# A change to a kernel

A Trainium2 kernel in raw Bass. Each change is traced through the code before it is run; then its result is given, and at the end why.

## The inputs

From the reference program:

~~~python
D_MODEL = 1024
BATCH = 1
SEQ = 256
DEPTH = 2
DEC_BATCH = 8
DEC_SEQ = 1
PAST_LEN = 2048
PAGE_SIZE = 128
N_MIXERS = 2
N_RET_LAYERS = (DEPTH + 1) // 2
N_GLA_LAYERS = DEPTH // 2
RET_HEADS = 4
RET_DK = D_MODEL // RET_HEADS
RET_DV = 2 * RET_DK
RET_CHUNK = 64
ROPE_BASE = 10000.0
GLA_HEADS = 4
GLA_DK = D_MODEL // (2 * GLA_HEADS)
GLA_DV = D_MODEL // GLA_HEADS
GLA_RANK = 16
GLA_TAU = 16.0
GLA_CHUNK = 16
N_EXPERTS = 64
TOP_K = 8
N_GROUPS = 8
TOPK_GROUPS = 4
D_EXPERT = D_MODEL // 4
D_SHARED = D_EXPERT
ROUTED_SCALE = 2.5
MOE_BLOCK = 128
EPS = 1e-6
kernel_name = "hybrid_retnet_gla_moe_adaln_step"
_drawn_inputs = setup_inputs
def setup_inputs(seed: int = 0) -> dict:
    key = jax.random.key(seed)
    ks = iter(jax.random.split(key, 40))
    def nrm(shape, scale):
        return jax.random.normal(next(ks), shape, jnp.float32) * scale
    def gain(shape):
        return 1.0 + nrm(shape, 0.02)
    D = D_MODEL
    ret_w = 2 * RET_HEADS * RET_DK + 2 * RET_HEADS * RET_DV
    gla_w = 2 * GLA_HEADS * GLA_DK + 2 * GLA_HEADS * GLA_DV
    return {
        "x_prompt": nrm((BATCH, SEQ, D), 1.0),
        "x_sample": nrm((DEC_BATCH, DEC_SEQ, D), 1.0),
        "state_ret": nrm((N_RET_LAYERS, DEC_BATCH, RET_HEADS, RET_DK, RET_DV), 0.1),
        "state_gla": nrm((N_GLA_LAYERS, DEC_BATCH, GLA_HEADS, GLA_DK, GLA_DV), 0.1),
        "c_prompt": nrm((BATCH, D), 1.0),
        "c_sample": nrm((DEC_BATCH, D), 1.0),
        "ret_w_in": nrm((N_RET_LAYERS, D, ret_w), D ** -0.5),
        "ret_norm_g": gain((N_RET_LAYERS, RET_HEADS * RET_DV)),
        "ret_w_out": nrm((N_RET_LAYERS, RET_HEADS * RET_DV, D), (RET_HEADS * RET_DV) ** -0.5),
        "gla_w_in": nrm((N_GLA_LAYERS, D, gla_w), D ** -0.5),
        "gla_w_a1": nrm((N_GLA_LAYERS, D, GLA_RANK), D ** -0.5),
        "gla_w_a2": nrm((N_GLA_LAYERS, GLA_RANK, GLA_HEADS * GLA_DK), GLA_RANK ** -0.5),
        "gla_b_a": nrm((N_GLA_LAYERS, GLA_HEADS * GLA_DK), 0.1),
        "gla_norm_g": gain((N_GLA_LAYERS, GLA_HEADS * GLA_DV)),
        "gla_w_out": nrm((N_GLA_LAYERS, GLA_HEADS * GLA_DV, D), (GLA_HEADS * GLA_DV) ** -0.5),
        "ada_w": nrm((DEPTH, D, 6 * D), 0.5 * D ** -0.5),
        "ada_b": nrm((DEPTH, 6 * D), 0.02),
        "norm_mix_g": gain((DEPTH, D)),
        "norm_ffn_g": gain((DEPTH, D)),
        "moe_w_router": nrm((DEPTH, D, N_EXPERTS), D ** -0.5),
        "moe_router_bias": nrm((DEPTH, N_EXPERTS), 0.01),
        "moe_w_gate": nrm((DEPTH, N_EXPERTS, D, D_EXPERT), D ** -0.5),
        "moe_w_up": nrm((DEPTH, N_EXPERTS, D, D_EXPERT), D ** -0.5),
        "moe_w_down": nrm((DEPTH, N_EXPERTS, D_EXPERT, D), D_EXPERT ** -0.5),
        "sh_w_gate": nrm((DEPTH, D, D_SHARED), D ** -0.5),
        "sh_w_up": nrm((DEPTH, D, D_SHARED), D ** -0.5),
        "sh_w_down": nrm((DEPTH, D_SHARED, D), D_SHARED ** -0.5),
        "final_norm_g": gain((D,)),
    }
def setup_inputs(seed=0):
    import zlib
    import numpy as np
    out = dict(_drawn_inputs(seed))
    spreads = {}
    factors = {'ret_norm_g': 2.702, 'gla_norm_g': 5.946, 'final_norm_g': 3.088}
    for name, (base, spread) in spreads.items():
        noise = np.random.default_rng([zlib.crc32(name.encode()), seed]).standard_normal(out[name].shape)
        drawn = base * np.exp(spread * noise) if base else spread * noise
        out[name] = __import__('jax').numpy.asarray(drawn.astype(out[name].dtype))
    for name, factor in factors.items():
        out[name] = (out[name] * factor).astype(out[name].dtype)
    return out
~~~

## The kernel

This version passes the check below. Parts that the changes do not touch are left out, as marked.

~~~python
import concourse.bass as bass
import numpy as np
from concourse import mybir
from contextlib import ExitStack
F32 = mybir.dt.float32
BF16 = mybir.dt.bfloat16
I32 = mybir.dt.int32
ALU = mybir.AluOpType
ACT = mybir.ActivationFunctionType
AX = mybir.AxisListType
P = 128
D = 1024
# ... lines 13 to 96 left out
def build(nc, inp, out):
    ctx = ExitStack()
    with ctx:
# ... lines 100 to 113 left out
        k.sem = lambda name: k.mine.append(nc.alloc_semaphore(name=name)) or k.mine[-1]
# ... lines 115 to 131 left out
        k.ps = ctx.enter_context(nc.psum_tensor("ps", [P, 8, 512], F32))
# ... lines 133 to 223 left out
def load_until(k, sp, last):
    while k.issued < min(last, len(k.plan)):
# ... lines 226 to 250 left out
    both = k.scratch[:, k.size - ROUTER:k.size]
# ... lines 252 to 330 left out
        nc.vector.tensor_copy(k.before16[:, :], k.const("before"))
# ... lines 332 to 384 left out
    def __init__(self, k, layer, which, sq, tmp, root, bank, summed=False):
# ... lines 386 to 456 left out
def retention(k):
# ... lines 458 to 496 left out
    first = Setup(k, squares, tmp[:, 0], tmp[:, 1])
# ... lines 498 to 523 left out
    with nc.Block() as block:
        @block.sync
        def _(sp):
            first.sync(sp)
# ... lines 528 to 533 left out
        def _(pe):
# ... lines 535 to 577 left out
            first.tensor(pe)
            pe.wait_ge(first.s_cc, 1)
            products(0)
            pe.wait_ge(first.s_vc, 1)
# ... lines 582 to 584 left out
            pe.wait_ge(first.s_samples, 1)
            for t in range(16):
# ... lines 587 to 598 left out
                project(t, 0, 2 * (t % 2), first.s_h if t == 0 else None)
# ... lines 600 to 753 left out
        def _(v):
# ... lines 755 to 787 left out
            first.vector(v)
# ... lines 789 to 791 left out
            first.modulate_samples(v)
# ... lines 793 to 915 left out
        def _(act):
            def rows_out(g, rows=cond_rows):
# ... lines 918 to 920 left out
                nc.scalar.copy(rows[:, g % 2], k.ps[:, 4, 0:256]).then_inc(s_row, 1)
# ... lines 922 to 929 left out
            first.scalar(act)
            rows_out(0)
            rows_out(1)
            first.modulate(act)
            def samples_out(h):
                act.wait_ge(s_v3t, h + 1)
                nc.scalar.copy(vs[0:COPIES, h * RDV:(h + 1) * RDV], k.ps[0:COPIES, 6, :]).then_inc(s_v3c, 1)
            for t in range(16):
# ... lines 938 to 941 left out
                if 4 <= t < 12:
                    wait_used(k, act, loads[t])
                    for m in range(2):
                        ins = nc.scalar.copy(vo[:, 2 * (t - 4) + m], k.ps[:, 2 * (t % 2) + m, 0:T])
# ... lines 946 to 957 left out
            def values_out(h):
# ... lines 959 to 961 left out
                for j in range(2):
                    ins = nc.scalar.copy(vn[:, h % 2, j, :], k.ps[:, j, :])
# ... lines 964 to 974 left out
            def state_out(h):
                for c, to in enumerate((q_flat, k_flat)):
                    act.wait_ge(s_st, 2 * h + c + 1)
                    nc.scalar.copy(to[:, 2 * h * T:2 * h * T + 512], k.ps[:, 2 + c, :]).then_inc(c_st, 1)
# ... lines 979 to 1037 left out
def gla(k, behind):
# ... lines 1039 to 1118 left out
    with nc.Block() as block:
# ... lines 1120 to 1159 left out
        def _(pe):
            behind.tensor(pe)
            def project(t, m, bank, chunks=range(DC), first=False):
                w = slot(k, loads[t], 256)
                for c in chunks:
                    if first:
# ... lines 1166 to 1255 left out
            for t in range(first_gate):
# ... lines 1257 to 1261 left out
                project(t, 0, 2 * (t % 2), first=t == 0)
# ... lines 1263 to 1543 left out
        def _(act):
# ... lines 1545 to 1553 left out
            def copies(t):
                wait_used(k, act, loads[t])
                for m in range(2):
                    src = k.ps[:, 2 * (t % 2) + m, 0:T]
                    if t < 2:
                        ins = nc.scalar.copy(kk[:, 2 * t + m], src)
                    elif t < 6:
                        ins = nc.scalar.copy(vo[:, 2 * (t - 2) + m], src)
# ... lines 1562 to 1564 left out
            def sample_value_out(h):
                act.wait_ge(s_v3t, h + 1)
                nc.scalar.copy(vs[0:COPIES, h * GDV:(h + 1) * GDV], k.ps[0:COPIES, 6, 0:GDV]).then_inc(s_v3c, 1)
# ... lines 1568 to 1582 left out
            def values_out(h):
# ... lines 1584 to 1586 left out
                nc.scalar.copy(vn[:, h % 2].rearrange("p j n -> p (j n)"), k.ps[:, 4, :]).then_inc(c_v, 1)
# ... lines 1588 to 1607 left out
            nc.scalar.copy(low, k.ps[0:RANK, 5, 0:T]).then_inc(s_lowc, 1)
# ... lines 1609 to 1663 left out
            nc.scalar.copy(cond_rows[:, 1], k.ps[:, GLA_MID_BANK, 0:256]).then_inc(s_row, 1)
            act.wait_ge(s_out, 2 * 2 * NS)
            for c in range(DC):
                act.wait_ge(s_x, c + 1)
                nc.scalar.activation(squares[:, c, :], k.x[:, c, :], ACT.Square).then_inc(s_sq, 1)
                if c == 4:
                    wait_used(k, act, groups[GLA_LATE][-1])
                    nc.scalar.copy(cond_rows[:, 0], k.ps[:, 1, 0:256]).then_inc(s_row, 1)
# ... lines 1672 to 1743 left out
def experts(k, layer):
# ... lines 1745 to 1756 left out
    PAIRS = EPI // 2
    LAST = ROUNDS - 1
    RANKED = NE - EPI
    def tiles(r):
        return {HEAVY: PAIRS + 1, LAST - 1: 1, LAST: 1}.get(r, PAIRS) if isinstance(r, int) else PAIRS
    def light(r):
        return tiles(r) == 1
    def done_tiles(r, late):
        return sum(tiles(q) for q in range(r)) if isinstance(r, int) else PAIRS * r + late
    def own_done(r):
        return sum(min(tiles(q), PAIRS) for q in range(r + 1)) if isinstance(r, int) else PAIRS * r + PAIRS
# ... lines 1768 to 1858 left out
    (s_hot, s_idx, s_idxc, s_gat, g_even, g_odd, s_ht, s_htc, s_own, s_sil, s_hid, s_hidt, s_hidtc, s_dn,
     s_rhi, s_rest, s_mid, s_part, s_scat, s_add, s_count) = (k.sem(f"{tag}_{n}") for n in (
         "one_hot", "rows_listed", "rows_listed_out", "gathered", "gathered_out_even",
         "gathered_out_odd", "slots_first", "slots_first_out", "slot_weight", "silu", "hidden",
# ... lines 1863 to 1907 left out
    def row_numbers(pairs, bank=4, to=rows_at):
# ... lines 1909 to 1999 left out
    def rounds_pool(pool):
# ... lines 2001 to 2011 left out
        for r in range(LAST + 1):
# ... lines 2013 to 2018 left out
            for p in range(tiles(r)):
# ... lines 2020 to 2025 left out
    def list_rows(pe, r, bank=4):
# ... lines 2027 to 2032 left out
        if tiles(r) != PAIRS:
# ... lines 2034 to 2038 left out
    def gather(pe, r, late=0):
        d = done_tiles(r, late)
        pe.wait_ge(s_got, 16 * (d + tiles(r)))
        for q in range(2 * tiles(r)):
            p, b = divmod(q, 2)
            if q >= 2:
                pe.wait_ge(g_odd if b else g_even, d + p)
            for c in range(4):
                d0 = (4 * b + c) * P
                mm = nc.tensor.transpose(k.ps[:, b, c * P:(c + 1) * P], xtok_of(p)[:, d0:d0 + P], ident)
            mm.then_inc(s_gat, 1)
    def spread_slots(pe, p):
        for t in range(TT):
            n = P if t < 2 else NS
            mm = nc.tensor.matmul(k.ps[:, 4 + p, (t + 1) * EW - 6 - n:(t + 1) * EW],
                                  hot[:, t, 2 * p:2 * p + 2, :].rearrange("p e s -> p (e s)"),
                                  eye_w[:, p, t, P - n:EW], start=True, stop=True)
        return mm
    def four_slots_first(pe):
        for t in range(TT):
            n = P if t < 2 else NS
            mm = nc.tensor.matmul(k.ps[:, 4, (t + 1) * EW4 - 12 - n:(t + 1) * EW4], hot4[:, t, :],
                                  eye_w4[:, t, P - n:EW4], start=True, stop=True)
        return mm
    def four_up(p, name, bank, blocks, of=PLACE):
        j = int(name == "moe_w_up")
        for c in range(DC):
            for e, lo in blocks:
                n = place(name, e, of)
                mm = nc.tensor.matmul(k.ps[lo:lo + 32, bank, j * DE:(j + 1) * DE], xg_of(p)[:, c, lo:lo + 32],
                                      slot(k, n, DE)[:, c, :], start=(c == 0), stop=(c == DC - 1))
                if c == DC - 1 and (e, lo + 32) not in blocks:
                    mm.then_inc(k.ring_free[n % RING], 1)
    def four_down(p, blocks, half, of=PLACE):
        for m in range(FC):
            for e, lo in blocks:
                n = place("moe_w_down", e, of)
                mm = nc.tensor.matmul(k.ps[lo:lo + 32, 6 + half, :], hid_t[:, p, m, lo:lo + 32],
                                      slot(k, n, D)[:, m, half * 512:(half + 1) * 512],
                                      start=(m == 0), stop=(m == FC - 1))
                if m == FC - 1 and half == 1 and (e, lo + 32) not in blocks:
                    mm.then_inc(k.ring_free[n % RING], 1)
        if half == 0:
            mm.then_inc(s_dn, 1)
    def wait_light(pe, r, name):
        for e in range(EPI):
            n = place(name, e, LIGHT_PLACE)
            pe.wait_ge(k.ring_full[n % RING], 16 * (r + n // RING + 1))
    def slots_first(pe):
        for p in range(PAIRS):
            mm = spread_slots(pe, p)
        mm.then_inc(s_ht, 1)
    def last_spread(pe, follow):
        d = done_tiles(LAST, 0)
        pe.wait_ge(s_htc, LAST + 1)
        for half in range(2):
            if half:
                wait_light(pe, LAST, "moe_w_down")
                four_down(0, LIGHT_BLOCKS, 1, LIGHT_PLACE)
                if follow:
                    follow(pe, 0)
                    follow(pe, 1)
            pe.wait_ge(s_part, 2 * d + 1 + half)
            for c in range(4 * half, 4 * half + 4):
                pe.wait_ge(s_add, DC * (LAST + 1) + c - 1)
                nc.tensor.matmul(k.ps[:, c % 2, 0:T], last_rows[:, c * P:(c + 1) * P], last_token,
                                 start=True, stop=True).then_inc(s_scat, 1)
                if half and follow:
                    follow(pe, c - 2)
    def spread(pe, r, late=0, n=PAIRS):
        d = done_tiles(r, late)
        pe.wait_ge(s_htc, r + 1)
        for c in range(DC):
            if c % 4 == 0:
                pe.wait_ge(s_part, 2 * (d + n) - 1 + c // 4)
            pe.wait_ge(s_add, DC * (r + 1) + c - 1)
            for p in range(n):
                for s in range(3):
                    mm = nc.tensor.matmul(k.ps[:, c % 2, 0:T], parts_of(p)[:, s, c * P:(c + 1) * P],
                                          slot_token[:, p, :], start=(p == 0 and s == 0),
                                          stop=(p == n - 1 and s == 2))
            mm.then_inc(s_scat, 1)
    def x_rows(pe, c):
        pe.wait_ge(s_add, DC * (LAST + 1) + c + 1)
        mm = final_rows(k, pe, c)
        if c % 4 == 3:
            mm.then_inc(s_final, 1)
    def hidden_first(pe, p, bank, d, at=0):
        pe.wait_ge(s_hid, d + p + 1)
        for m in range(FC):
            mm = nc.tensor.transpose(k.ps[:, bank, at + m * P:at + (m + 1) * P], hidden_chunk(p, m), ident)
        mm.then_inc(s_hidt, 1)
    def pe_round(pe, r, late=0):
# ... lines 2132 to 2143 stand in the diff
                    pe.wait_ge(k.ring_full[n % RING], 16 * (r + n // RING + 1))
                for c in range(DC):
                    for e in (2 * p, 2 * p + 1):
                        n, lo = place(name, e), CAP * (e % 2)
                        w = slot(k, n, DE)
                        if first and (name, e) in ROUND[0:EARLY]:
                            w = early_slot(k, layer, ROUND.index((name, e)))
                        elif isinstance(r, int) and r == 1 and (name, e) == AHEAD:
                            w = ahead
                        mm = nc.tensor.matmul(k.ps[lo:lo + CAP, 2 + p, j * DE:(j + 1) * DE],
                                              xg[:, p, c, lo:lo + CAP], w[:, c, :],
                                              start=(c == 0), stop=(c == DC - 1))
                        if c == DC - 1:
                            mm.then_inc(k.ring_free[n % RING], 1)
        for j, name in enumerate(("moe_w_gate", "moe_w_up") if heavy else ()):
            for p in range(PAIRS):
                for e in (2 * p, 2 * p + 1):
                    n = place(name, e, LIGHT_PLACE)
                    pe.wait_ge(k.ring_full[n % RING], 16 * (r + n // RING + 1))
                for c in range(DC):
                    for e in (2 * p, 2 * p + 1):
                        n, lo = place(name, e, LIGHT_PLACE), CAP * (e % 2)
                        mm = nc.tensor.matmul(k.ps[lo:lo + CAP, 2 + p, j * DE:(j + 1) * DE],
                                              xg[:, p, c, lo:lo + CAP], slot(k, n, DE)[:, c, :],
                                              start=(c == 0), stop=(c == DC - 1))
                        if c == DC - 1 and e >= len(HEAVY_TILE):
                            mm.then_inc(k.ring_free[n % RING], 1)
                        elif c == DC - 1 and j == 1 and e == 1:
                            mm.then_inc(h_done, 1)
            pe.wait_ge(s_rest, 2 * d)
            four_up(PAIRS, name, THIRD_BANK, HEAVY_BLOCKS, LIGHT_PLACE)
        if not first:
            spread(pe, r - 1, late, tiles(r - 1))
            pe.wait_ge(s_part, 2 * d)
        if light(r):
            wait_light(pe, r, "moe_w_up")
            four_up(0, "moe_w_up", 3, LIGHT_BLOCKS, LIGHT_PLACE)
        for p in range(min(tiles(r), PAIRS)):
            if heavy:
                hidden_first(pe, p, 6, d, at=p * DE)
            else:
                hidden_first(pe, p, 6 + p, d)
# ... lines 2186 to 2192 stand in the diff
            elif isinstance(r, int) and light(r + 1):
                four_slots_first(pe).then_inc(s_ht, 1)
            else:
                slots_first(pe)
        if light(r):
            pe.wait_ge(s_hidtc, d + 1)
            if last:
                pe.wait_ge(s_first_half, 16 * EPI)
            else:
                wait_light(pe, r, "moe_w_down")
            for half in range(1 if last else 2):
                four_down(0, LIGHT_BLOCKS, half, LIGHT_PLACE)
        for p in range(0 if light(r) else PAIRS):
            pe.wait_ge(s_hidtc, d + 2)
            for e in (2 * p, 2 * p + 1):
                n = place("moe_w_down", e)
                pe.wait_ge(k.ring_full[n % RING], 16 * (r + n // RING + 1))
            for half in range(2):
                if p:
                    pe.wait_ge(s_rest, 2 * d + 2 * (p - 1) + half + 1)
                elif heavy and half:
                    pe.wait_ge(s_hid, d + PAIRS + 1)
                for m in range(FC):
                    for e in (2 * p, 2 * p + 1):
                        n, lo = place("moe_w_down", e), CAP * (e % 2)
                        mm = nc.tensor.matmul(k.ps[lo:lo + CAP, 6 + half, :], hid_t[:, p, m, lo:lo + CAP],
                                              slot(k, n, D)[:, m, half * 512:(half + 1) * 512],
                                              start=(m == 0), stop=(m == FC - 1))
                        if m == FC - 1 and half == 0:
                            if e % 2:
                                mm.then_inc(s_dn, 1)
                        elif m == FC - 1 and not (heavy and e < len(HEAVY_TILE)):
                            mm.then_inc(k.ring_free[n % RING], 1)
                        elif m == FC - 1 and e == 1:
                            mm.then_inc(h_done, 1)
            if heavy and p == 0:
                hidden_first(pe, PAIRS, 3, d)
                pe.wait_ge(s_rhi, 2 * d + 1)
                slots_first(pe)
        if heavy:
            pe.wait_ge(s_hidtc, d + 3)
# ... lines 2234 to 2239 stand in the diff
        def token_major(t, n0, n):
            if t:
                pe.wait_ge(s_natc, t)
            for c in range(DC):
                mm = nc.tensor.transpose(k.ps[0:n, 6 + c // 4, (c % 4) * P:(c % 4 + 1) * P],
                                         k.h[:, c, n0:n0 + n], ident)
            mm.then_inc(s_nat, 1)
        def shared(j, m, chunks):
            w = slot(k, n_sh + j, DE)
            for c in chunks:
                mm = nc.tensor.matmul(k.ps[:, 2 + 2 * j + m, 0:T], w[:, c, m * P:(m + 1) * P], k.h[:, c, :],
                                      start=(c == 0), stop=(c == DC - 1))
            return mm
        cond_products(k, pe, k.ps[:, 4], fill)
        pe.wait_ge(s_w, 32)
        pe.wait_ge(pre.s_samples, 1)
        for c in range(DC):
            pe.wait_ge(pre.s_h, c + 1)
            mm = nc.tensor.matmul(k.ps[0:NE, 1, 0:T], wr[:, c, :], k.h[:, c, :], start=(c == 0),
                                  stop=(c == DC - 1))
        mm.then_inc(s_log, 1)
        token_major(0, *TOKENS[0])
        pe.wait_ge(s_frow, 1)
        cond_transpose(k, k.ps[:, 2], fill_rows).then_inc(s_fcrt, 1)
        pe.wait_ge(s_sig, 1)
        for t, (t0, n) in enumerate(TOKENS):
            mm = nc.tensor.transpose(k.ps[0:n, 0, t * NE:(t + 1) * NE], score_t[:, t0:t0 + n], ident[0:NE, 0:NE])
        mm.then_inc(s_sc, 1)
        token_major(1, *TOKENS[1])
        wait_slot(k, pe, n_sh)
        pe.wait_ge(s_fmod, 1)
        shared(0, 0, range(DC)).then_inc(s_shg, 1)
        token_major(2, *TOKENS[2])
        shared(0, 1, range(DC)).then_inc(k.ring_free[n_sh % RING], 1)
        pe.wait_ge(s_ch, 1)
        for u in range(TT + 1):
            for s in range(min(u + 1, TT)):
                mm = nc.tensor.matmul(k.ps[:, 1, u * NE:(u + 1) * NE],
                                      k.ones16[:, :] if s != u else k.before16[:, :], chosen[:, s, :],
                                      start=(s == 0), stop=(s == min(u, TT - 1)))
        mm.then_inc(s_rk, 1)
        wait_slot(k, pe, n_sh + 1)
        shared(1, 0, range(DC))
        pe.wait_ge(s_natc, TT)
        list_rows(pe, 0, bank=6)
# ... lines 2285 to 2292 stand in the diff
        for c in range(DC):
            if c >= 4:
                pe.wait_ge(s_shx, c - 3)
            for m in range(FC):
                mm = nc.tensor.matmul(k.ps[:, DOWN_BANK[c % 4], 0:T], w[:, m, c * P:(c + 1) * P], sh_hid[:, m],
                                      start=(m == 0), stop=(m == FC - 1))
            mm.then_inc(s_shd if c < DC - 1 else k.ring_free[(n_sh + 2) % RING], 1)
            if c == 1:
                pe.wait_ge(s_ranked, 1)
                nc.tensor.matmul(k.ps[0:1, 0, 0:RANKED], k.row16[0:NE, 0:1], by_rank, start=True, stop=True)\
                    .then_inc(s_sorted, 1)
        pe.wait_ge(s_count, 1)
        gather(pe, 0)
        pe.wait_ge(s_shx, DC)
        list_rows(pe, 1, bank=6)
        pe_round(pe, 0)
        pe_round(pe, 1)
        with pe.Fori(2, HEAVY - 2) as r:
            pe_round(pe, r)
        for r in range(HEAVY - 2, LAST):
            if r == LAST - 1:
                announce_branch(pe, "pe")
            pe_round(pe, r)
        read_pairs(pe, "pe")
    def one_hot(v):
        nc.vector.tensor_tensor(hot, left[:, :, 0:EPI].unsqueeze(3).to_broadcast([P, TT, EPI, CAP]),
                                slot_number.unsqueeze(1).unsqueeze(1).to_broadcast([P, TT, EPI, CAP]),
                                ALU.is_equal).then_inc(s_hot, 1)
    def slots_of(to, of, e, wide):
        return nc.vector.tensor_tensor(to, of[:, :, bass.ds(e, 1)].to_broadcast([P, TT, wide]),
                                       slot_number[:, 0:wide].unsqueeze(1).to_broadcast([P, TT, wide]),
                                       ALU.is_equal)
    def weights_of(to, e):
        return nc.vector.tensor_copy(to, w_parts[:, :, bass.ds(e, 1), :].rearrange("p t o s -> p t (o s)"))
    def take(eng, r, b, copy, sem, late=0):
        for p in range(tiles(r)):
            eng.wait_ge(s_gat, 2 * done_tiles(r, late) + 2 * p + b + 1)
            copy(xg_of(p)[:, 4 * b:4 * b + 4, :].rearrange("p c n -> p (c n)"), k.ps[:, b, :]).then_inc(sem, 1)
    def last_of(kind, r, p):
        if light(r):
            return place(kind, EPI - 1, LIGHT_PLACE)
        return place(kind, 2 * p + 1 if p < PAIRS else HEAVY_BLOCKS[-1][0],
                     LIGHT_PLACE if tiles(r) > PAIRS else PLACE)
    def rows_done(eng, r, p, half, d):
        if half == 0:
            eng.wait_ge(s_dn, d + p + 1)
        elif tiles(r) > PAIRS and p == 0:
            eng.wait_ge(h_done, H_DOWN)
        else:
            n = last_of("moe_w_down", r, p)
            eng.wait_ge(k.ring_free[n % RING], r + n // RING + 1)
    def rank_experts(v):
        link = lambda ins: k.dve.link(v, ins)
        link(nc.vector.scalar_tensor_tensor(load_key, count, float(NE), iota[:, 0:NE], ALU.mult, ALU.add))
        link(nc.vector.memset(load_key[:, 0:EPI], -1.0))
        link(nc.vector.scalar_tensor_tensor(compare[0:NE, 0:NE], load_key[0:NE], 1.0, ident[0:NE, 0:NE],
                                            ALU.mult, ALU.mult, accum_out=own_key[0:NE]))
        link(nc.vector.scalar_tensor_tensor(compare[0:NE, 0:NE], load_key[0:NE], own_key[0:NE, 0:1],
                                            ones[0:NE, 0:NE], ALU.is_gt, ALU.mult, accum_out=own_rank[0:NE]))
        nc.vector.tensor_tensor(by_rank[:, 0:RANKED], iota[0:NE, 0:RANKED],
                                own_rank[0:NE, 0:1].to_broadcast([NE, RANKED]), ALU.is_equal).then_inc(s_ranked, 1)
    def list_order(v):
        v.wait_ge(s_sorted, 1)
        listed = k.ps[0:1, 0, 0:RANKED]
        h0, n_heavy = HEAVY * EPI, len(HEAVY_TILE)
        for to, of, n in ((EPI, n_heavy, h0 - EPI), (h0, 0, n_heavy), (h0 + n_heavy, h0 - EPI + n_heavy, NE - h0 - n_heavy)):
            ins = nc.vector.tensor_scalar(order[0:1, to:to + n], listed[:, of:of + n], -1.0, float(TP),
                                          ALU.mult, ALU.add)
        ins.then_inc(s_count, 1)
        v.wait_ge(s_count, 1)
    def count_blocks(v):
        link = lambda ins: k.dve.link(v, ins)
        nc.vector.max(out=heaviest, in_=load_key)
        link(nc.vector.tensor_scalar(light_key, load_key, -1.0, None, ALU.mult))
        link(nc.vector.memset(light_key[:, 0:EPI], -1.0e6))
        link(nc.vector.max(out=lightest, in_=light_key))
        link(nc.vector.tensor_scalar(load_bonus, load_key, heaviest[:, 2:3], None, ALU.is_ge))
        link(nc.vector.scalar_tensor_tensor(load_bonus, load_key, heaviest[:, 0:1], load_bonus, ALU.is_ge, ALU.add))
        link(nc.vector.scalar_tensor_tensor(load_bonus, light_key, lightest[:, 2 * EPI - 1:2 * EPI], load_bonus,
                                            ALU.is_ge, ALU.subtract))
# ... lines 2373 to 2389 left out
        link(nc.vector.tensor_copy(extra[0:1, 0:1], found[0:1, 0, 0:1]))
        crossed = compare[0:1, 0:8 * NE].rearrange("p (b e) -> p b e", b=8)
        for b in range(0, XB, 8):
            link(nc.vector.tensor_tensor(crossed, ends[0:1, :].unsqueeze(1).to_broadcast([1, 8, NE]),
                                         iota[0:1, b:b + 8].unsqueeze(2).to_broadcast([1, 8, NE]), ALU.is_le))
            link(nc.vector.tensor_reduce(lookup[0:1, b:b + 8], crossed, AX.X, ALU.add))
        link(nc.vector.tensor_scalar(lookup[0:1, 0:XB], lookup[0:1, 0:XB], NE - 1.0, None, ALU.min))
        link(nc.vector.tensor_copy(extra[0:1, 1:1 + XB], lookup[0:1, 0:XB]))
        nc.vector.memset(limits[:, 0:1], 1.0)
        nc.vector.memset(limits[:, 1:3], 1.0 + CAP)
        nc.vector.memset(limits[:, 3:4], 1.0 + 2 * CAP).then_inc(s_count, 1)
    def add_spread(v, r):
        v.wait_ge(s_add, DC * (r + 1))
        for c in range(DC):
            v.wait_ge(s_scat, DC * r + c + 1)
            nc.vector.tensor_tensor(acc[:, c, :], acc[:, c, :], k.ps[:, c % 2, 0:T], ALU.add).then_inc(s_add, 1)
    def add_last(v, c, src, done):
        nc.vector.tensor_tensor(keep_small[:, c, :], src[:, TP:T], x_gate[:, c, 1:NCOND], ALU.mult)\
            .then_inc(s_keep, 1)
        nc.vector.scalar_tensor_tensor(k.x[:, c, 0:TP], src[:, 0:TP], x_gate[:, c, 0:1], k.x[:, c, 0:TP],
                                       ALU.mult, ALU.add)
        v.wait_ge(s_keep, done + 1)
        return nc.vector.tensor_tensor(k.x[:, c, TP:T], keep_small[:, c, :], k.x[:, c, TP:T], ALU.add)
    def next_slots(v, r, of):
        v.wait_ge(s_ht, r)
        if light(r):
            for e, lo in LIGHT_BLOCKS:
                weights_of(eye_w4[:, :, P + 3 * e:P + 3 * e + 3], of[e])
                ins = slots_of(hot4[:, :, lo:lo + 32], left, of[e], 32)
            ins.then_inc(s_hot, 1)
            return
        for e in range(EPI):
            weights_of(eye_w[:, e // 2, :, P + 3 * (e % 2):P + 3 * (e % 2) + 3], of[e])
        if tiles(r) > PAIRS:
            for e, lo, wide in HEAVY_TILE:
                slots_of(hot4[:, :, lo:lo + wide], over, of[e], wide)
            for i, (e, lo) in enumerate(HEAVY_BLOCKS):
                weights_of(eye_w4[:, :, P + 3 * i:P + 3 * i + 3], of[e])
        for e in range(EPI):
            ins = slots_of(hot[:, :, e, :], left, of[e], CAP)
        ins.then_inc(s_hot, 1)
    def hidden(v, p, d, bank=None):
        v.wait_ge(s_sil, d + p + 1)
        nc.vector.scalar_tensor_tensor(hid[:, p, :], silu[:, p, :], slot_weight[:, p:p + 1],
                                       k.ps[:, 2 + p if bank is None else bank, DE:2 * DE],
                                       ALU.mult, ALU.mult).then_inc(s_hid, 1)
    def vector_round(v, r, late=0, beside=None):
        first, last = isinstance(r, int) and r == 0, isinstance(r, int) and r == LAST
        heavy = tiles(r) > PAIRS
        more = not isinstance(r, int) or r + 2 <= LAST
        d = done_tiles(r, late)
        if not first and not last:
            v.wait_ge(s_idx, r + 2)
            if tiles(r + 1) > PAIRS:
                nc.vector.tensor_scalar(rows_at[:, PAIRS:PAIRS + 1], k.ps[:, 4, IDX + 1:IDX + 2], -1.0,
                                        float(ABSENT), ALU.mult, ALU.add)
            row_numbers(min(tiles(r + 1), PAIRS)).then_inc(s_idxc, 1)
        v.wait_ge(s_ht, r + 1)
        for p in range(min(tiles(r), PAIRS)):
            (own_four(p) if light(r) else own_weights(p)).then_inc(s_own, 1)
        v.wait_ge(s_own, own_done(r))
        if beside:
            beside(v)
        if last:
            for c in range(DC):
                v.wait_ge(s_scat, DC * (r - 1) + c + 1)
                add_last(v, c, k.ps[:, c % 2, 0:T], DC + c).then_inc(s_add, 1)
        elif light(r):
            add_spread(v, r - 1)
            v.wait_ge(s_add, DC * (r + 1))
            for c in range(DC):
                ins = add_last(v, c, acc[:, c, :], c)
            k.dve.link(v, ins)
        if light(r):
            n = last_of("moe_w_up", r, 0)
            v.wait_ge(k.ring_free[n % RING], r + n // RING + 1)
            hidden(v, 0, d, bank=3)
        for p in range(0 if light(r) else PAIRS):
            hidden(v, p, d)
            if p == 0 and more:
# ... lines 2470 to 2476 stand in the diff
            k.dve.link(v, own_four(PAIRS))
            hidden(v, PAIRS, d, bank=THIRD_BANK)
        elif more:
            next_slots(v, r + 2, of)
        def low_part(q):
            p, half = divmod(q, 2)
            cols = slice(half * 512, (half + 1) * 512)
            v.wait_ge(s_mid, 2 * d + q + 1)
# ... lines 2485 to 2490 stand in the diff
            if not first or q >= 2:
                v.wait_ge(s_part, 2 * d + q - 1)
            nc.vector.tensor_tensor(rest[:, half], k.ps[:, 6 + half, :], parts_of(p)[:, 0, cols],
                                    ALU.subtract).then_inc(s_rest, 1)
            v.wait_ge(s_rest, 2 * d + q + 1)
            nc.vector.tensor_copy(parts_of(p)[:, 1, cols], rest[:, half]).then_inc(s_mid, 1)
            low_part(q)
            if heavy and q == 1:
                next_slots(v, r + 2, of)
    def four_slots_out(to):
        four = k.ps[:, 4, 0:TT * EW4]
        nc.scalar.copy(to[:, 0:TP].rearrange("p (t n) -> p t n", t=2),
                       four[:, 0:2 * EW4].rearrange("p (t n) -> p t n", t=2)[:, :, 0:P])
        return nc.scalar.copy(to[:, TP:T], four[:, TT * EW4 - 12 - NS:TT * EW4 - 12])
    def slots_out(act, r):
        act.wait_ge(s_own, own_done(r))
        if light(r):
            four_slots_out(last_token if r == LAST else slot_token[:, 0]).then_inc(s_htc, 1)
            return
        nc.scalar.copy(slot_token[:, 0:PAIRS, 0:TP].rearrange("p b (t n) -> p b t n", t=2),
                       k.ps[:, 4:6, 0:2 * EW].rearrange("p b (t n) -> p b t n", t=2)[:, :, :, 0:P])
        nc.scalar.copy(slot_token[:, 0:PAIRS, TP:T],
                       k.ps[:, 4:6, TT * EW - 6 - NS:TT * EW - 6]).then_inc(s_htc, 1)
    def scalar_round(act, r, late=0):
        first, last = isinstance(r, int) and r == 0, isinstance(r, int) and r == LAST
        heavy = tiles(r) > PAIRS
        d = done_tiles(r, late)
        for p in range(tiles(r)):
            if heavy and p == 0:
                act.wait_ge(h_done, H_GATE_UP)
            else:
                n = last_of("moe_w_gate" if light(r) else "moe_w_up", r, p)
                act.wait_ge(k.ring_free[n % RING], r + n // RING + 1)
            bank = 2 + p if p < PAIRS else THIRD_BANK
            nc.scalar.activation(silu[:, p, :], k.ps[:, bank, 0:DE], ACT.Silu).then_inc(s_sil, 1)
        if first:
            act.wait_ge(s_ht, 1)
        else:
            act.wait_ge(s_scat, DC * r)
        slots_out(act, r)
        def hidden_out(p, bank, at=0):
            act.wait_ge(s_hidt, d + (max(p + 1, PAIRS) if heavy else p + 1))
            nc.scalar.copy(hid_t[:, p].rearrange("p m s -> p (m s)"), k.ps[:, bank, at:at + DE])\
                .then_inc(s_hidtc, 1)
        for p in range(min(tiles(r), PAIRS)):
            if heavy:
# ... lines 2537 to 2548 stand in the diff
            if last:
                nc.scalar.copy(last_rows[:, cols], k.ps[:, 6 + half, :]).then_inc(s_part, 1)
                continue
            nc.scalar.copy(parts_of(p)[:, 0, cols], k.ps[:, 6 + half, :]).then_inc(s_rhi, 1)
            if heavy and q == 1:
                hidden_out(PAIRS, 3)
    def rounds_vector(v):
        link = lambda ins: k.dve.link(v, ins)
        nc.vector.memset(score[:, TT - 1, :], 1.0)
        link(nc.vector.memset(chosen[:, TT - 1, :], 0.0))
        nc.vector.memset(biased[:, TT - 1, :], 0.0)
        pre.vector(v)
        v.wait_ge(s_fcrt, 1)
        cond_store(k, FILL[layer] // 6, FILL[layer] % 6, k.ps[:, 2]).then_inc(s_fmod, 1)
        if layer == 0:
            v.wait_ge(s_fmod, 1)
            cond_gains(k, 1, 0)
        v.wait_ge(s_sc, 1)
        v.wait_ge(s_w, 32)
        scores = k.ps[:, 0, 0:TT * NE].rearrange("p (t e) -> p t e", t=TT)
        nc.vector.tensor_tensor(biased[0:NS, 2, :], scores[0:NS, 2, :], bias[0:NS], ALU.add)
        link(nc.vector.tensor_tensor(biased[:, 0:2], scores[:, 0:2],
                                     bias.unsqueeze(1).to_broadcast([P, 2, NE]), ALU.add))
        for t in range(TT):
            for g in range(NG):
                ins = nc.vector.max(out=best[:, t, g, :], in_=biased[:, t, g * 8:(g + 1) * 8])
        link(ins)
        link(nc.vector.tensor_tensor(gscore, best[:, :, :, 0], best[:, :, :, 1], ALU.add))
        mine = gscore.unsqueeze(3).to_broadcast([P, TT, NG, NG])
        other = gscore.unsqueeze(2).to_broadcast([P, TT, NG, NG])
        nc.vector.tensor_tensor(beats, other, mine, ALU.is_gt)
        link(nc.vector.tensor_tensor(ties, other, mine, ALU.is_equal))
        tri = k.const("gtri").rearrange("p (g n) -> p g n", g=NG).unsqueeze(1).to_broadcast([P, TT, NG, NG])
        link(nc.vector.tensor_tensor(ties, ties, tri, ALU.mult))
        link(nc.vector.tensor_tensor(beats, beats, ties, ALU.add))
        link(nc.vector.tensor_reduce(gmask, beats, AX.X, ALU.add))
        link(nc.vector.tensor_scalar(gmask, gmask, TOPG - 0.5, None, ALU.is_lt))
        open_ = gmask.unsqueeze(3).to_broadcast([P, TT, NG, 8])
        b4 = biased.rearrange("p t (g n) -> p t g n", g=NG)
        link(nc.vector.tensor_tensor(b4, b4, open_, ALU.mult))
        link(nc.vector.tensor_scalar(gmask, gmask, 1.0, 1.0e30, ALU.subtract, ALU.mult))
        link(nc.vector.tensor_tensor(b4, b4, open_, ALU.add))
        for t in range(TT):
            ins = nc.vector.max(out=top[:, t, :], in_=biased[:, t, :])
        link(ins)
        for t in range(TT):
            ins = nc.vector.match_replace(out=open_left[:, t, :], in_to_replace=top[:, t, :],
                                          in_values=biased[:, t, :], imm_value=-3.0e38)
        link(ins)
        nc.vector.tensor_tensor(chosen[0:NS, 2, :], open_left[0:NS, 2, :], biased[0:NS, 2, :], ALU.not_equal)
        nc.vector.tensor_tensor(chosen[:, 0:2], open_left[:, 0:2], biased[:, 0:2], ALU.not_equal).then_inc(s_ch, 1)
        v.wait_ge(s_ch, 1)
        v.wait_ge(s_rk, 1)
        ranks = k.ps[:, 1, 0:TT * NE].rearrange("p (t e) -> p t e", t=TT)
        link(nc.vector.scalar_tensor_tensor(left, ranks, 1.0, chosen, ALU.add, ALU.mult))
        one_hot(v)
        link(nc.vector.tensor_copy(count, k.ps[:, 1, TT * NE:(TT + 1) * NE]))
        nc.vector.tensor_copy(score[0:NS, 2, :], scores[0:NS, 2, :])
        nc.vector.tensor_copy(score[:, 0:2], scores[:, 0:2]).then_inc(s_rkc, 1)
        v.wait_ge(s_rkc, 1)
        link(nc.vector.tensor_tensor(weight, score, chosen, ALU.mult))
        link(nc.vector.tensor_reduce(total, weight, AX.X, ALU.add))
        v.wait_ge(s_idx, 1)
        row_numbers(PAIRS, bank=6, to=first_rows_at).then_inc(s_idxc, 1)
        link(nc.vector.tensor_scalar(w_sum[:, 0, :, 0], k.const("valid"), -1.0, 1.0, ALU.mult, ALU.add))
        link(nc.vector.tensor_tensor(total, total, w_sum[:, 0, :, 0], ALU.add))
        link(nc.vector.reciprocal(total, total))
        link(nc.vector.tensor_tensor(weight, weight, total.unsqueeze(2).to_broadcast([P, TT, NE]), ALU.mult))
        link(nc.vector.tensor_scalar(weight, weight, SCALE, None, ALU.mult))
        link(nc.vector.tensor_copy(w_parts[:, :, :, 0], weight))
        link(nc.vector.tensor_tensor(w_rest, weight, w_parts[:, :, :, 0], ALU.subtract))
        link(nc.vector.tensor_copy(w_parts[:, :, :, 1], w_rest))
        link(nc.vector.tensor_tensor(w_parts[:, :, :, 2], w_rest, w_parts[:, :, :, 1], ALU.subtract))
        nc.vector.tensor_copy(eye_w[:, :, :, P:EW], w_parts[:, :, 0:EPI, :].rearrange(
            "p t (b e) s -> p b t (e s)", b=PAIRS)).then_inc(s_w0, 1)
        wait_used(k, v, n_sh + 1)
        for m in range(FC):
            v.wait_ge(s_shs, m + 1)
            v.wait_ge(s_kept, 16 * TT)
            nc.vector.tensor_tensor(sh_hid[:, m], sh_silu[:, m], k.ps[:, 4 + m, 0:T], ALU.mult).then_inc(s_shh, 1)
# ... lines 2629 to 2632 left out
        take(v, 0, 0, nc.vector.tensor_copy, g_even)
        v.wait_ge(s_idx, 2)
        row_numbers(PAIRS, bank=6).then_inc(s_idxc, 1)
# ... lines 2636 to 2645 left out
    def rounds_scalar(act):
        def token_rows_out(t, n):
            act.wait_ge(s_nat, t + 1)
            nc.scalar.copy(token_rows[t][0:n, :].rearrange("p (k q) -> p k q", k=DC),
# ... lines 2650 to 2659 left out
        nc.scalar.copy(fill_rows, k.ps[:, 4, 0:256]).then_inc(s_frow, 1)
# ... lines 2661 to 2672 left out
        for c in range(DC):
# ... lines 2674 to 2677 left out
            nc.scalar.copy(acc[:, c, :], k.ps[:, DOWN_BANK[c % 4], 0:T]).then_inc(s_shx, 1)
        take(act, 0, 1, nc.scalar.copy, g_odd)
# ... lines 2680 to 2689 left out
    (x_hot, x_idx, x_idxc, x_gat, x_ht, x_got, x_tok, x_gu, x_sil, x_hid, x_hidt, x_hidtc, x_dn, x_hi,
     x_rest, x_part, x_scat, x_add, x_step, x_own, x_go, x_keep) = (k.sem(f"{tag}_extra_{n}") for n in (
         "one_hot", "rows_listed", "rows_listed_out", "gathered", "slots_first", "gathered_out",
# ... lines 2693 to 2874 left out
    def tail_scalar(act):
# ... lines 2876 to 2879 left out
        with nc.body(more, valid_engines=here):
            scalar_round(act, LAST)
            with act.Fori(0, pairs) as i:
                for b in range(2):
                    act.wait_ge(x_gat, 2 * i + b + 1)
                    nc.scalar.copy(xg[:, 0, 4 * b:4 * b + 4, :].rearrange("p c n -> p (c n)"), k.ps[:, b, :])\
# ... lines 2886 to 2888 left out
                nc.scalar.copy(slot_token[:, 0, 0:TP].rearrange("p (t n) -> p t n", t=2),
                               k.ps[:, 4, 0:2 * EW].rearrange("p (t n) -> p t n", t=2)[:, :, 0:P])
                nc.scalar.copy(slot_token[:, 0, TP:T], k.ps[:, 4, TT * EW - 6 - NS:TT * EW - 6])\
# ... lines 2892 to 2895 left out
                nc.scalar.copy(hid_t[:, 0].rearrange("p m s -> p (m s)"), k.ps[:, 3, 0:DE]).then_inc(x_hidtc, 1)
                for half in range(2):
                    act.wait_ge(x_dn, 2 * i + half + 1)
                    nc.scalar.copy(row_parts[:, 0, 0, half * 512:(half + 1) * 512], k.ps[:, 6 + half, :])\
# ... lines 2900 to 2914 left out
        if layer == 0:
            nxt.scalar(act)
            wait_used(k, act, next_group[-1])
            nc.scalar.copy(next_rows(k), k.ps[:, 4, 0:256]).then_inc(tail.s_rows, 1)
# ... lines 2919 to 2948 left out
~~~

## The check

Each version is built for the chip and then run in the instruction-level simulator with its race detector on. The run must end, and the outputs must be finite and agree with the reference within bounds. A version can fail by a data race, a semaphore race, a deadlock, NaN or inf, wrong values, a read of memory that it has not written, or a refusal by the build. The simulator fills memory that was never written with NaN and refuses most reads of bytes that still belong to an earlier tile.

## Change 1, to the kernel above

~~~diff
--- before.py
+++ after.py
@@ -2132,12 +2132,16 @@
         first, last = isinstance(r, int) and r == 0, isinstance(r, int) and r == LAST
         heavy = tiles(r) > PAIRS
         d = done_tiles(r, late)
-        pe.wait_ge(g_even, d + tiles(r))
-        pe.wait_ge(g_odd, d + tiles(r))
+        taken = 1 if first else tiles(r)
+        pe.wait_ge(g_even, d + taken)
+        pe.wait_ge(g_odd, d + taken)
         if light(r):
             wait_light(pe, r, "moe_w_gate")
             four_up(0, "moe_w_gate", 2, LIGHT_BLOCKS, LIGHT_PLACE)
         for p in range(0 if light(r) or heavy else PAIRS):
+            if first and p:
+                pe.wait_ge(g_even, d + p + 1)
+                pe.wait_ge(g_odd, d + p + 1)
             for j, name in enumerate(("moe_w_gate", "moe_w_up")):
                 for e in (2 * p, 2 * p + 1):
                     n = place(name, e)
@@ -2186,7 +2190,8 @@
         if not last:
             if not first:
                 pe.wait_ge(s_add, DC * r + DC)
-            gather(pe, r + 1, late)
+            if not heavy:
+                gather(pe, r + 1, late)
             pe.wait_ge(s_htc, r + 1)
             if heavy:
                 four_slots_first(pe).then_inc(h_done, 1)
@@ -2234,6 +2239,7 @@
             for half in range(2):
                 pe.wait_ge(s_rest, 2 * d + 2 * (PAIRS - 1) + half + 1)
                 four_down(PAIRS, HEAVY_BLOCKS, half)
+            gather(pe, r + 1, late)
         if not isinstance(r, int) or r + 2 <= LAST:
             list_rows(pe, r + 2)
     def rounds_tensor(pe):
@@ -2285,8 +2291,8 @@
         shared(1, 1, range(DC)).then_inc(k.ring_free[(n_sh + 1) % RING], 1)
         pe.wait_ge(s_eye, 1 + 3 * (PAIRS + 1))
         pe.wait_ge(s_w0, 1)
+        slots_first(pe)
         pe.wait_ge(s_shh, FC)
-        slots_first(pe)
         wait_slot(k, pe, n_sh + 2)
         w = slot(k, n_sh + 2, D)
         pe.wait_ge(s_idxc, 1)
@@ -2470,7 +2476,7 @@
                 of = [expert_at(v, (r + 2) * EPI + e) for e in range(EPI)]
         if not first and not light(r):
             add_spread(v, r - 1)
-        if not last:
+        if not last and not heavy:
             take(v, r + 1, 0, nc.vector.tensor_copy, g_even, late)
         if heavy:
             v.wait_ge(h_done, H_SLOTS)
@@ -2485,6 +2491,8 @@
             nc.vector.tensor_tensor(parts_of(p)[:, 2, cols], rest[:, half], parts_of(p)[:, 1, cols],
                                     ALU.subtract).then_inc(s_part, 1)
         for q in range(0 if last else 2 * tiles(r)):
+            if heavy and q == 2 * PAIRS:
+                take(v, r + 1, 0, nc.vector.tensor_copy, g_even, late)
             p, half = divmod(q, 2)
             cols = slice(half * 512, (half + 1) * 512)
             v.wait_ge(s_rhi, 2 * d + q + 1)
@@ -2537,12 +2545,14 @@
                 hidden_out(p, 6, at=p * DE)
             else:
                 hidden_out(p, 6 + p)
-        if not last:
+        if not last and not heavy:
             take(act, r + 1, 1, nc.scalar.copy, g_odd, late)
         if heavy:
             act.wait_ge(s_hid, d + 3)
             four_slots_out(slot_token[:, PAIRS])
         for q in range(2 * tiles(r)):
+            if heavy and q == 2 * PAIRS:
+                take(act, r + 1, 1, nc.scalar.copy, g_odd, late)
             p, half = divmod(q, 2)
             cols = slice(half * 512, (half + 1) * 512)
             rows_done(act, r, p, half, d)
~~~

### Trace

1. The hunks, in diff order.
 - pe_round start: the opening waits on `g_even`/`g_odd` drop to `d + 1` in round 0; a second wait is added before pair 1. Touches `xg` and gate/up banks 2 and 3.
 - pe_round middle: `gather(pe, r + 1, late)` is skipped in the heavy round. Touches banks 0 and 1, `s_gat`, `s_got`.
 - pe_round end: the heavy round gathers after `four_down(PAIRS, ...)`.
 - rounds_tensor: `slots_first(pe)` moves ahead of `pe.wait_ge(s_shh, FC)`. Touches banks 4 and 5, `s_ht`, `s_shh`.
 - vector_round, twice: the heavy round's even `take` moves to `q == 2 * PAIRS`.
 - scalar_round, twice: the odd `take` moves to the same place.

2. Sizes. `EPI` experts sit in `PAIRS = EPI // 2` pairs. `s_eye` is awaited at `1 + 3 * (PAIRS + 1)`, and `slot_token[:, 0:PAIRS]` is copied from `k.ps[:, 4:6, ...]`, so PAIRS is 2 and EPI is 4. With SEQ 256 and 8 sample rows, T is 264 and TT is 3. The copy into `eye_w[:, :, :, P:EW]` of `(e s)` with two experts and three parts makes EW = 134.

3. Round 0 gather waits. For r = 0, d = 0 and `taken` is 1. The PE waits for g_even and g_odd at 1, then pair 0 reads `xg[:, 0, ...]`. `take` copies p = 0 first into `xg_of(p)` and increments once per tile, so count 1 means tile 0 is present on each side. For p = 1 the new wait asks for 2, and `take` reaches 2 after tile 1. Could the later wait meet a different increment? Vector is the printed incrementer of g_even and Scalar of g_odd, one count per tile. Could the takers wait for the PE? `gather(pe, 0)` is issued before `pe_round(pe, 0)`, with its own q >= 2 waits on count 1, so the PE has already issued both tiles. This closes. In non-first rounds `taken` equals `tiles(r)`, as before.

4. Reuse of banks 0 and 1 after round 0. The next use is `gather(pe, 1)` inside the same round, which follows the p = 1 wait in PE program order; both banks have then been evacuated twice. Between, `list_rows(pe, 1, bank=6)` and gate/up into banks 2 and 3 leave banks 0 and 1 alone as far as printed. Closed by `pe.wait_ge(g_even, d + p + 1)` and its odd twin.

5. Heavy round: can the moved gather deadlock? Let d be the tiles done before it. The PE order is now pair downs, `four_down(PAIRS, HEAVY_BLOCKS, half)` after `s_rest` reaches 2d + 3 and 2d + 4, then gather. Vector increments `s_rest` for q = 0 to 3 before it reaches q == 4, where it takes. Scalar makes `s_rhi` for q = 0 to 3 before it takes at q == 4. So neither engine enters `take` before supplying what `four_down` needs. Next, gather for q >= 2 waits for `d' + p`, with d' = d + 3, and tile 0's take supplies it. Scalar's `rows_done` for p = 2 follows its take; `s_dn` for that tile was issued by the PE before the gather. No cycle appears in the printed lines.

6. Heavy round: data order. The take writes `xg` for round r + 1. Is the heavy round's `xg`, including its third tile, still being read? The PE issues all heavy gate/up matmuls before the gather, and the Trainium skill states that matmuls start and complete in program order. A take waits for `s_gat` from the later transposes, so those reads are done. Banks 0 and 1 are free after `pe.wait_ge(s_add, DC * r + DC)`, which precedes the gather; the value of THIRD_BANK is left out, but the last read under that name, by `hidden(v, PAIRS, ...)`, precedes Vector's q loop and hence the `s_rest` counts that gate the gather. Next-round reads wait on g_even/g_odd at `d' + tiles(r + 1)`. `list_rows(pe, r + 2)` still follows. Closed.

7. The moved `slots_first(pe)`. The PE order is now:
 `shared(1, 1, range(DC)).then_inc(k.ring_free[(n_sh + 1) % RING], 1)`
 `pe.wait_ge(s_eye, ...)`
 `pe.wait_ge(s_w0, 1)`
 `slots_first(pe)`
 `pe.wait_ge(s_shh, FC)`
 In `shared`, the target is `k.ps[:, 2 + 2 * j + m, 0:T]`; for j = 1 that is bank 4 for m = 0 and bank 5 for m = 1, columns 0 to 263. These hold the shared expert's up projection.

8. Targets of `slots_first`: `spread_slots` writes `k.ps[:, 4 + p, (t + 1) * EW - 6 - n:(t + 1) * EW]`, bank 4 for p = 0 and bank 5 for p = 1. At t = 0, n = 128, so columns 0 to 133; at t = 1, columns 134 to 267; at t = 2, n = 8, columns 388 to 401. With `start=True` the first two overwrite all 264 columns of the up projection.

9. Who reads those columns? Vector in `rounds_vector`:
 `nc.vector.tensor_tensor(sh_hid[:, m], sh_silu[:, m], k.ps[:, 4 + m, 0:T], ALU.mult).then_inc(s_shh, 1)`
 once per m, so FC = 2 increments. `wait_ge(s_shh, FC)` was the wait that put both reads before the overwrite. Does another wait on the PE still cover it?

10. `s_w0`: its increment hangs on the `eye_w` copy, which Vector issues before `wait_used(k, v, n_sh + 1)` and before the m loop. Count 1 therefore says nothing about the reads, which are later on the same engine. They must further pass `wait_used`, `s_shs` at m + 1 and `s_kept` at 16 * TT, the last counting DMA completions by its multiple of 16. The PE waits for neither `s_shs` nor `s_kept` there.

11. `s_eye`: its increments are in omitted lines; its name and the count 1 + 3 * 3 suit the preparation of the `eye_w` tables, and no printed line ties it to `s_shh`. `s_hot`, awaited or not, is incremented by `one_hot` well before the reads. Nothing printed orders Vector's reads of banks 4 and 5 before the new writes.

12. Direction in time: Vector's wait on slot n_sh + 1 needs the PE's `shared(1, 1)` to complete, so the reads start only about when the PE is ready to go on. With `s_w0` already met, the PE runs straight into bank 4 while Vector starts on it or still waits for `s_kept`. The PSUM page of the Trainium skill says a TensorE write with a VectorE read in one bank and quadrant collides, unarbitrated. Even without overlap in the same cycle, the accesses have no ordering edge.

13. Weighing. The gather moves and the split round 0 wait close. The moved `slots_first` leaves an unordered PE write against a Vector read in banks 4 and 5, in the first layer's preparation, before any round starts. Corrupted shared-expert values would follow too, but the race is met at the access itself. The forecast is a data race on those PSUM banks.

Verdict before the run: it fails with a data race (chance of passing: 4 in 100).

### Result

The version failed with a data race.

~~~text
PsumBankConflict: PSUM bank conflict (core 0): DVE READ(ps) and the earlier PE WRITE(ps) both use PSUM bank 4, partitions 0-31, and nothing orders them: the earlier instruction is PE instruction #1154 and engine DVE is only synchronized with PE instructions through #1151.
Prior Instruction I-3850 :  PE Matmult out=[dt.float32@ps_set+2436:[[4096, 128], [1, 14]]] in=[dt.bfloat16@scratch_set+9348:[[38656, 128], [1, 14]], dt.bfloat16@scratch_set+8704:[[38656, 128], [1, 128]]] start_tensor_calc=True stop_tensor_calc=True tile_size=(128, 128) tile_position=(0, 0) 
Current Instruction I-6863 : DVE TensorTensor wait:S[moe0_rows_stored]>=48 out=[dt.float32@scratch_set:[[19328, 128], [1, 264]]] in=[dt.float32@scratch_set+6485:[[19328, 128], [1, 264]], dt.float32@ps_set+2048:[[4096, 128], [1, 264]]] op=AluOpType.mult  update:S[moe0_shared_hidden]++1
~~~

## Trying a fix

Steps 7 to 11 found this: PE #1154, a `slots_first` matmul, writes bank 4 while DVE I-6863, the `sh_hid` multiply, reads it, synchronized only through PE #1151. The repair must put `wait_ge(s_shh, FC)` before `slots_first(pe)`, so banks 4 and 5 are both read first.

~~~diff
--- before.py
+++ after.py
@@ -2292,6 +2292,6 @@
         pe.wait_ge(s_eye, 1 + 3 * (PAIRS + 1))
         pe.wait_ge(s_w0, 1)
+        pe.wait_ge(s_shh, FC)
         slots_first(pe)
-        pe.wait_ge(s_shh, FC)
         wait_slot(k, pe, n_sh + 2)
         w = slot(k, n_sh + 2, D)
~~~

Both increments of `s_shh` hang on the reads of banks 4 and 5, so count `FC` orders them before every write of `slots_first`. Vector reaches them without `s_ht`, so no cycle arises and no count changes. The split round 0 wait and the late heavy gather now run for the first time. Their printed counts close, but the left-out aliases behind `xtok_of` and `xg_of` could hide a second fault, a modest risk. Chance of passing: 85 in 100.

The patched version passed the check.

The run confirms that the swap cures the fault: the PE reaches `slots_first(pe)` only after both counted reads of banks 4 and 5. The patched version was not run on a chip. It gives up one part of the change, the early `slots_first`; the split round 0 wait and the moved heavy gather and takes stay and passed with it, though no run tested either alone.

## Why change 1 failed

The deciding rule comes from the message: two engines' accesses to one PSUM bank in the same 32-partition quadrant need an ordering edge, even at disjoint columns. Before the change, `pe.wait_ge(s_shh, FC)` stood ahead of `slots_first(pe)` and supplied it. A run on a chip could go wrong (not tried): the PE could overwrite unread values, and the PSUM page of the Trainium skill says that colliding readers mostly get wrong data.

The trace in hindsight. Steps 7 to 10 decided it: the displaced wait, the column sums and the point that `s_w0` precedes the reads. Recounted, 134, 268, 388 and 402 as slice bounds hold.

Step 11 rested partly on omitted `s_eye` increments; the message confirms that nothing ordered the pair. Step 6 left THIRD_BANK's number unseen. The split round 0 wait and the moved heavy gather and takes, closed in steps 3 to 6, also stand in the patched version, which passed, so the simulator accepted them together; that pass settles nothing about a chip.

To carry over. When a producer is moved ahead of a semaphore wait, list which accesses by other engines to its destination banks, in the quadrants it writes, that wait covered, and check whether a wait still ahead of it counts an increment made once those accesses have completed.
